# A change to a kernel

A Trainium2 kernel in raw Bass. Each change is traced through the code before it is run; then its result is given, and at the end why.

## The inputs

From the reference program:

~~~python
D_MODEL = 1024
BATCH = 1
SEQ = 1024
DEPTH = 1
D_MIX = D_MODEL
D_POOL = D_MIX // 2
POOL_WINDOWS = (2, 4, 8, 16)
N_POOL_GROUPS = len(POOL_WINDOWS)
POOL_GROUP = D_POOL // N_POOL_GROUPS
HEAD_DIM = 64
D_ATTN = D_MIX - D_POOL
N_HEADS = D_ATTN // HEAD_DIM
N_KV_HEADS = 2
GQA_GROUP = N_HEADS // N_KV_HEADS
D_KV = N_KV_HEADS * HEAD_DIM
WINDOW = 128
BLOCK = 128
IN_WIDTHS = (D_POOL, D_POOL, D_ATTN, D_KV, D_KV, D_ATTN)
D_IN = sum(IN_WIDTHS)
EPS = 1e-6
NEG_INF = -1e30
CHUNK = 64
Q_BLOCK = 128
H_FOX = 8
H_CHK = 8
W_FOX = H_FOX * HEAD_DIM
W_CHK = H_CHK * HEAD_DIM
LEFT_CHUNKS = 8
MAX_REL = 128
N_REL = 2 * MAX_REL + 1
N_BRANCH = 2
D_FF = 4 * D_MODEL
NEG = -1e30
N_IN = 3 * W_FOX + H_FOX + 3 * W_CHK + N_BRANCH * D_MODEL
SPLITS = tuple(np.cumsum([W_FOX, W_FOX, W_FOX, H_FOX, W_CHK, W_CHK, W_CHK]).tolist())
_drawn_inputs = setup_inputs
def setup_inputs(seed=0):
    out = dict(first_inputs(seed))
    for name, value in second_inputs(seed + 1).items():
        if name != "x":
            out[name + "_2"] = value
    return out
def setup_inputs(seed=0):
    import zlib
    import numpy as np
    out = dict(_drawn_inputs(seed))
    spreads = {}
    factors = {'attn_sinks': 5.432,
     'norm1_2': 8.0,
     'rel_bias_2': 3.264,
     'norm2_2': 3.597,
     'final_norm_2': 2.673}
    for name, (base, spread) in spreads.items():
        noise = np.random.default_rng([zlib.crc32(name.encode()), seed]).standard_normal(out[name].shape)
        drawn = base * np.exp(spread * noise) if base else spread * noise
        out[name] = __import__('jax').numpy.asarray(drawn.astype(out[name].dtype))
    for name, factor in factors.items():
        out[name] = (out[name] * factor).astype(out[name].dtype)
    return out
~~~

## The kernel

This version passes the check below. Parts that the changes do not touch are left out, as marked.

~~~python
import concourse.bass as bass
from concourse import mybir
from contextlib import ExitStack
F32 = mybir.dt.float32
F32R = mybir.dt.float32r
ALU = mybir.AluOpType
ACT = mybir.ActivationFunctionType
EPS = 1e-6
# ... lines 9 to 22 stand in the diff
    def __init__(self, plan, engine, name, urgency, unit=1, slack=0):
        self.engine, self.name, self.urgency, self.unit = engine, name, urgency, unit
        self.slack = slack
        self.steps = []
        self.sem = plan.scope.enter_context(plan.nc.semaphore(name))
        plan.streams.append(self)
    def __call__(self, cost, emit, *after):
        flat, todo = [], list(after)
        while todo:
            a = todo.pop(0)
            if isinstance(a, (list, tuple)):
                todo = list(a) + todo
            elif a is not None:
                flat.append(a)
        s = Step(self, self.unit * (len(self.steps) + 1), cost, emit, flat)
        self.steps.append(s)
        return s
class Plan:
# ... lines 41 to 43 left out
    def merge(self):
        steps = [s for st in self.streams for s in st.steps]
        for s in steps:
            s.late = s.urgency
        best = None
        for n in range(ROUNDS):
            queues = self.forward(n > 0)
            end = max(s.done for s in steps if s.stream.unit == 1)
            if best is None or end < best[0]:
# ... lines 53 to 55 left out
    def backward(self, queues, end):
        users = {}
        last = {}
        for e, q in queues.items():
            for i, s in enumerate(q):
                users.setdefault(s, [])
                if i + 1 < len(q) and e == "tensor":
                    users[s].append((q[i + 1], 0))
                elif s.value < s.stream.unit * len(s.stream.steps):
                    users[s].append((s.stream.steps[s.value // s.stream.unit], 0))
                for d in s.after:
                    users.setdefault(d, []).append((s, delay(d.stream.engine, e) + s.stream.slack))
        for s in sorted(users, key=lambda s: -s.begin):
            done = min([u.late - gap for u, gap in users[s]], default=end)
            s.late = done - (s.cost + 2500 if s.stream.unit == 16 else s.cost)
    def forward(self, ranked):
        queues = {e: [] for e in ("tensor", "vector", "scalar", "gpsimd", "sync")}
        free = dict.fromkeys(queues, 0.0)
        by = {e: [s for s in self.streams if s.engine == e] for e in queues}
        at = {s.name: 0 for s in self.streams}
        wire = port = 0.0
        left = sum(len(s.steps) for s in self.streams)
        for s in self.streams:
            for st in s.steps:
                st.begin = st.done = None
        while left:
            best = None
            for e, streams in by.items():
                mine = None
                for s in streams:
                    i = at[s.name]
# ... lines 87 to 93 stand in the diff
                        t = max(t, d.done + delay(d.stream.engine, e) + s.slack)
                    if st.shared:
                        t = max(t, port - 130)
                    rank = st.late if ranked else st.urgency
                    if mine is None or (t, rank) < mine[:2]:
                        mine = (t, rank, s.name, st, s)
                if mine and (best is None or mine[0] < best[0]):
                    best = (mine[0], e, mine[3], mine[4])
            if best is None:
                stuck = [(s.name, at[s.name], [(d.stream.name, d.value) for d in s.steps[at[s.name]].after
                                               if d.done is None])
                         for s in self.streams if at[s.name] < len(s.steps)]
                raise ValueError("no step can begin: %r" % stuck[:12])
            t, e, st, s = best
            st.begin = t
            if st.shared:
                port = t + st.cost
            if s.unit == 16:
                wire = max(wire, t + 1600) + st.cost
                st.done = wire + 900
                free[e] = t + 430
            else:
                st.done = t + st.cost
                free[e] = st.done
            at[s.name] += 1
            queues[e].append(st)
            left -= 1
        return queues
    def emit(self, engine, queue):
        seen = {}
        for st in queue:
            for d in st.after:
                if seen.get(d.stream.name, 0) < d.value:
                    engine.wait_ge(d.stream.sem, d.value)
                    seen[d.stream.name] = d.value
            st.emit(engine).then_inc(st.stream.sem, st.stream.unit)
def delay(source, sink):
    return 260 if sink == "tensor" else 200 if source == "tensor" or source == sink else 140
class Ring:
    def __init__(self, n):
        self.n, self.next, self.users = n, 0, [[] for _ in range(n)]
    def take(self):
        i = self.next % self.n
        self.next += 1
        old, self.users[i] = self.users[i], []
        return i, old
    def free(self, i, *steps):
        self.users[i] = [s for s in steps if s is not None]
# ... lines 142 to 145 left out
def act(n):
    return 95 + 0.83 * n
def dve_shared(n):
    return Shared(75 + 1.04 * n)
# ... lines 150 to 155 left out
def two_block_kernel(nc, xt, w1, wo1, w2, wfa, wba, wbb, wo2, wup, wdn, poolw, vec, alibi, relb,
# ... lines 157 to 159 left out
    oad = nc.dram_tensor("oa_scratch", (4, 128, 1024), F32, kind="Internal").ap()
    obd = nc.dram_tensor("ob_scratch", (4, 128, 1024), F32, kind="Internal").ap()
    gd = nc.dram_tensor("gate_scratch", (16, 128, 1024), F32, kind="Internal").ap()
    cd = nc.dram_tensor("c_scratch", (64, 128), F32, kind="Internal").ap()
    x2d = nc.dram_tensor("x2_scratch", (2, 128, 8, H), F32, kind="Internal").ap()
    fd = nc.dram_tensor("f_scratch", (7, 128, 14, H), F32, kind="Internal").ap()
    fsd = nc.dram_tensor("fs_scratch", (2, 128, 4, H), F32, kind="Internal").ap()
    with ExitStack() as scope:
        P = Plan(nc, scope)
# ... lines 169 to 190 left out
        Hh, Hl = named["Hh"], named["Hl"]
        Wh = sb(scope, "Wh", [128, 2, 1024], F32R)
        Wl = sb(scope, "Wl", [128, 2, 1024], F32R)
        Wr = sb(scope, "Wr", [128, 3, 1024])
# ... lines 195 to 226 left out
        T = named
        xa, C, y, xb, xe = T["xa"], T["C"], T["y"], T["xb"], T["xe"]
        acc, hb = T["acc"], T["hb"]
        def ps(name):
            return scope.enter_context(nc.psum_tensor(name, [128, H], F32))
        S = [ps("S%d" % i) for i in range(2)]
        TB = [ps("T%d" % i) for i in range(2)]
        PV = ps("PV")
        DB = [ps("D%d" % i) for i in range(3)] + S
        s_ring, t_ring, d_ring, pv_ring = Ring(2), Ring(2), Ring(3), Ring(1)
        ident = cst[:, 0:128]
        ones = cst[:, 128:256]
        pe_norm = Stream(P, "tensor", "pe_norm", 0)
# ... lines 240 to 245 left out
        a_sq = Stream(P, "scalar", "act_squares", 1)
# ... lines 247 to 251 left out
        a_w = Stream(P, "scalar", "act_weights", 5)
        v_norm = Stream(P, "vector", "dve_norm", 0)
# ... lines 254 to 261 left out
        v_w = Stream(P, "vector", "dve_weights", 5)
# ... lines 263 to 265 left out
        d_w = [Stream(P, "sync", "dma_w%d" % i, 2, 16) for i in range(3)]
        d_x = [Stream(P, "sync", "dma_x%d" % i, 1, 16) for i in range(8)]
# ... lines 268 to 271 left out
        def dma(stream, dst, src, kb, *after):
            return stream(kb * 1024 / 360.0, lambda e: e.dma_start(dst, src), *after)
        def once(name, dst, src, kb, *after, urgency=1):
            return dma(Stream(P, "sync", name, urgency, 16), dst, src, kb, *after)
        raw_ring, w_ring = Ring(3), Ring(2)
        on_pool = [False]
        def split(src, dst_hi, dst_lo, waits, *loads_after, rows=1):
            r, old = raw_ring.take()
            dst = Wr[:, r, :] if rows == 1 else Wr[:, r, :].rearrange("p (n c) -> p n c", n=rows)
            ld = dma(d_w[r], dst, src, 512, old, *loads_after)
            hi = a_w(act(1024), lambda e: e.copy(dst_hi, Wr[:, r, :]), ld, waits)
            sub = g_w if on_pool[0] else v_w
            lo = sub(pool2(1024) if on_pool[0] else dve_shared(1024), lambda e: e.tensor_tensor(
                dst_lo, Wr[:, r, :], dst_hi.bitcast(F32), ALU.subtract), hi, waits)
            raw_ring.free(r, hi, lo)
            return hi, lo
        def weights(src, rows=1):
            w, old = w_ring.take()
            hi, lo = split(src, Wh[:, w, :], Wl[:, w, :], old, rows=rows)
            return w, hi, lo
        def mm_group(out_ap, terms, waits, cost):
            n = len(terms)
            last = None
            for i in range(0, n, 4):
                part = terms[i:i + 4]
                def emit(e, part=part, i=i):
                    for j, (st, mv, _) in enumerate(part):
                        m = e.matmul(out_ap, st, mv, start=(i + j == 0), stop=(i + j == n - 1))
                    return m
                need = [s for t in part for s in t[2]]
                last = pe(cost * len(part), emit, waits if i == 0 else None, need)
            return last
        def product(wslot, hi, lo, kcount, koff, mh, ml, ready, n=H):
            d, old = d_ring.take()
            wh = lambda k: Wh[:, wslot, (koff + k) * 128:(koff + k + 1) * 128]
            wl = lambda k: Wl[:, wslot, (koff + k) * 128:(koff + k + 1) * 128]
            ks = k_order if kcount == 8 else range(kcount)
            terms = [(wh(k), mh(k), ready(k)[0:1] + [hi]) for k in ks]
            terms += [(wh(k), ml(k), ready(k)) for k in ks]
            terms += [(wl(k), mh(k), [lo]) for k in ks]
            return d, mm_group(DB[d][:, 0:n], terms, old, 227 * n // H)
        k_order = list(range(8))
        h_ready = [[None] * 8 for _ in range(2)]
        h_users = [None, None]
        def proj(job, half):
            w, hi, lo = job
            d, t = product(w, hi, lo, 8, 0, lambda k: Hh[:, half, k, :], lambda k: Hl[:, half, k, :],
                           lambda k: h_ready[half][k])
# ... lines 320 to 322 left out
        def flush():
            while later:
                later.pop(0)[1]()
        kept = {}
        def run_jobs(order, evac, keep=()):
            for src, key, halves in order:
                job = kept.pop(key) if key in kept else weights(src)
                if key in keep:
                    kept[key] = job
                for half in halves:
                    d, t = proj(job, half)
                    w_ring.free(job[0], t)
                    for x in later:
                        x[0] -= 1
                    while later and later[0][0] <= 0:
                        later.pop(0)[1]()
                    f = evac(key, half, d, t)
                    if f:
                        later.append(list(f))
        def split_to(hi_ap, lo_ap, src, n, waits, after, pool_lo):
            hi = a_norm(act(n), lambda e: e.copy(hi_ap, src), after, waits)
            lo = (g_w if pool_lo else v_nlo)(pool2(n) if pool_lo else dve_shared(n), lambda e: e.tensor_tensor(
                lo_ap, src, hi_ap.bitcast(F32), ALU.subtract), hi, after)
            return hi, lo
        c_ld = once("dma_cst", cst[:, :], consts[:, 0:256], 128, urgency=0)
# ... lines 348 to 354 stand in the diff
        vt_free = [warm]
        s_ring.free(0, warm)
        mhalf = g_n(300, lambda e: e.memset(sm[:, 12:16], -0.5))
        ms_t = sb(scope, "ms_t", [128, 8])
        rs_t = sb(scope, "rs_t", [128, 8])
# ... lines 360 to 365 stand in the diff
                s = a_sq(act(n), lambda e: e.activation(part, x, ACT.Square), ready, acc_free[half])
            else:
                i, old = hb_ring.take()
                s = a_sq(act(n), lambda e: e.activation(hb[:, i, cs], x, ACT.Square), ready, old)
                s = (add or v_sq)((pool2 if add else dve_shared)(n), lambda e: e.tensor_tensor(
# ... lines 371 to 387 stand in the diff
                    m = e.transpose(into[:, b * 128:b * 128 + 128],
                                    rs_t[:, half * 4 + b:half * 4 + b + 1].broadcast_to([128, 128]), ident)
                return m
            f = pe_norm((b1 - b0) * 109, lambda e: spread(e, bank), c)
            if extra:
                f = pe_norm((b1 - b0) * 109, lambda e: spread(e, extra[0]), c, extra[1])
            acc_free[half] = [a]
            return f
        def to_h(half, k, src, gcol, rs, waits):
            i, old = hb_ring.take()
            a = v_norm(dve(H) + 50, lambda e: e.scalar_tensor_tensor(
                hb[:, i, :], src[:, half, k, :], vc[:, gcol + k:gcol + k + 1], PV[:, :], ALU.mult, ALU.mult),
                rs, old, norm_in, loaded)
            hi = a_norm(act(H), lambda e: e.copy(Hh[:, half, k, :], hb[:, i, :]), a, waits)
            lo = v_nlo(dve_shared(H), lambda e: e.tensor_tensor(Hl[:, half, k, :], hb[:, i, :],
                                                          Hh[:, half, k, :].bitcast(F32), ALU.subtract), hi, waits)
            hb_ring.free(i, hi, lo)
            h_ready[half][k] = [hi, lo]
            return a, lo
        norm_in = []
        xl = [[None] * 4 for _ in range(2)]
        d_x[0].urgency = 0
        for i in range(3):
            d_w[i].urgency = 2 * i + 1
# ... lines 412 to 419 stand in the diff
        v_x = [Stream(P, "vector", "dve_x%d" % i, 4 * i) for i in range(2)]
        hb_ring = Ring(2)
        for half in range(2):
# ... lines 423 to 432 stand in the diff
            rs = rstd(half)
            rsb_ready[half] = a_norm(act(H), lambda e, half=half: e.copy(rsb[:, half, :], PV[:, :]), rs)
            pv_ring.free(0, rsb_ready[half])
        norm1_end = [lo] + rsb_ready
        v_sq.urgency = 0
        hb_ring = Ring(4)
        def scaled(half, d, t):
            return v_ev(dve(H), lambda e: e.tensor_tensor(DB[d][:, :], DB[d][:, :], rsb[:, half, :], ALU.mult), t,
                        rsb_ready[half])
        def cols(half):
            return slice(half * H, half * H + H)
        def q_evac(QQ, half, d, t, waits):
            cs, bank = cols(half), DB[d]
            h0 = a_ev(act(H), lambda e: e.activation(QQ(0)[0:64, cs], bank[0:64, :], ACT.Copy, scale=0.125), t, waits)
            h1 = a_ev(act(H), lambda e: e.activation(QQ(1)[64:128, cs], bank[64:128, :], ACT.Copy, scale=0.125), t)
            l0 = v_ev(dve(H), lambda e: e.scalar_tensor_tensor(
                QQ(0)[64:128, cs], bank[0:64, :], 0.125, QQ(0)[0:64, cs].bitcast(F32), ALU.mult, ALU.subtract), h1)
            l1 = v_ev(dve(H), lambda e: e.scalar_tensor_tensor(
                QQ(1)[0:64, cs], bank[64:128, :], 0.125, QQ(1)[64:128, cs].bitcast(F32), ALU.mult, ALU.subtract), h1)
            d_ring.free(d, l1)
            return [h1, l1]
        def k_evac(K, kset, half, d, t, waits):
            cs, bank = cols(half), DB[d]
            r = [slice(0, 64), slice(64, 128)]
            for h in range(2):
                hi = a_ev(act(H), lambda e, h=h: e.copy(K[r[h], h, 0, cs], bank[r[h], :]), t, waits)
            ends = [hi]
            for h in range(2):
                lo = v_ev(dve(H), lambda e, h=h: e.tensor_tensor(
                    K[r[h], h, 1, cs], bank[r[h], :], K[r[h], h, 0, cs].bitcast(F32), ALU.subtract), hi)
                ends.append(lo)
                ends.append(dma(d_k[kset][half][h], K[r[1 - h], h, :, cs].bitcast(F32), K[r[h], h, :, cs].bitcast(F32),
# ... lines 465 to 467 left out
        def v_copy(d, t, scale=None):
            if scale is not None:
                a = v_ev(dve(H), lambda e: e.tensor_tensor(vt[:, :], DB[d][:, :], rsb[:, scale, :], ALU.mult), t,
                         rsb_ready[scale], vt_free[0])
            else:
                a = a_ev(act(H), lambda e: e.copy(vt[:, :], DB[d][:, :]), t, vt_free[0])
            d_ring.free(d, a)
            return a
        def v_evac(V, half, ready, waits):
            d, old = d_ring.take()
# ... lines 478 to 481 left out
            t = pe(4 * 109, tr, ready, old)
# ... lines 483 to 485 left out
            hi = a_ev(act(H), lambda e: e.copy(dst[:, :, :, 0:64], src), t, waits)
            lo = v_ev(dve(H), lambda e: e.tensor_tensor(dst[:, :, :, 64:128], src,
                                                        dst[:, :, :, 0:64].bitcast(F32), ALU.subtract), hi, waits)
# ... lines 489 to 491 left out
        al = once("dma_alibi", alb[:, :, :], alibi, 1024, xl[1][3])
# ... lines 493 to 498 left out
        def swa_front(qt, b):
# ... lines 500 to 507 left out
            def qk(e):
                for hh in range(2):
                    o = S[si][:, hh * 256 + lo_col:hh * 256 + 256]
                    q = QQs[:, qt % 3, hh, b * 128:b * 128 + 128]
                    ks = slice(b * 128 + 128 - n, b * 128 + 128)
# ... lines 513 to 536 left out
        def swa_back(row):
# ... lines 538 to 557 left out
            _, pvold = pv_ring.take()
# ... lines 559 to 592 left out
        def ev1(key, half, d, t):
# ... lines 594 to 606 left out
            elif kind == "ag":
                s, st = silu2(d, t)
                ct = C[:, half, 4 + i, :]
                f = v_ev(dve_shared(H), lambda e: e.scalar_tensor_tensor(ct, ct, 0.5, tg[:, s, :], ALU.mult, ALU.mult),
                         st, o_done[i, half])
                tg_ring.free(s, f)
                c_done[half, 4 + i] = f
            elif kind == "u":
# ... lines 615 to 621 left out
                cp = v_ev(dve(H), lambda e: e.tensor_tensor(into, DB[d][:, :], rsb[:, half, :], ALU.mult), t,
# ... lines 623 to 627 left out
                for lv in range(g + 1):
                    dst, sh = bufs[lv % 2], 1 << lv
                    off2 = off + sh
                    last = v_ev(dve_shared(528 - off2), lambda e, dst=dst, src=src, off2=off2, off=off, sh=sh:
# ... lines 632 to 635 left out
                if half == 0:
                    m = v_ev(90, lambda e: e.tensor_tensor(pt[:, 0:16], src[:, 16:32], rcp[:, g, :], ALU.mult), waits, rc_ld)
                    v_ev(90, lambda e: e.tensor_tensor(pt[:, 0:16], pt[:, 0:16], uu[:, 16:32], ALU.subtract), m)
                    f = v_ev(dve_shared(496), lambda e: e.scalar_tensor_tensor(
                        pt[:, 16:H], src[:, 32:528], 1.0 / w, uu[:, 32:528], ALU.mult, ALU.subtract), last)
                else:
                    f = v_ev(dve_shared(H), lambda e: e.scalar_tensor_tensor(
                        pt, src[:, 16:528], 1.0 / w, uu[:, 16:528], ALU.mult, ALU.subtract), waits)
# ... lines 644 to 648 left out
        def pool_mix(g, half, s, st):
                m, old = d_ring.take()
                mx = pe(858, lambda e: e.matmul(DB[m][:, :], pwt[:, g * 128:g * 128 + 128], pb[:, half, :],
                                                start=True, stop=True), pooled[g, half], old, pw)
                pb_free[half] = mx
                f = v_ev(dve(H), lambda e: e.scalar_tensor_tensor(
                    C[:, half, g, :], DB[m][:, :], sm[:, 8 + g:9 + g], tg[:, s, :], ALU.mult, ALU.mult),
                    mx, st, hsc, norm1_end)
                d_ring.free(m, f)
                tg_ring.free(s, f)
                c_done[half, g] = f
        pooled, gated = {}, {}
        attn1_end = []
        J = lambda lst: [(w1[n], key, halves) for n, key, halves in lst]
        both = [0, 1]
        first = ((12, ("k", 0)), (8, ("q", 0)), (13, ("v", 0)), (9, ("q", 1)))
        places = ((QQs[:, 2, 0, :], QQs[:, 2, 1, :]), (T["W4"][:, 0, :], T["W4"][:, 1, :]),
# ... lines 666 to 690 stand in the diff
        on_pool[0] = True
        d_ring.n = 5
        d_ring.users += [list(s_ring.users[i]) for i in range(2)]
        together(0, resident[0], resident[1])
        together(0, resident[2])
# ... lines 696 to 701 stand in the diff
        w_ring.free(0, together(1, resident[2]))
        w_ring.free(1, together(1, resident[3]))
        flush()
        for i in range(2):
            s_ring.users[i] = d_ring.users[3 + i]
        d_ring.n = 3
        d_ring.next = 0
        attention1(0)
        attention1(1)
        run_jobs(J([(10, ("q", 2), both)]), ev1)
        attention1(2)
        run_jobs(J([(11, ("q", 3), both)]), ev1)
        attention1(3)
        run_jobs(J([(14 + i, ("ag", i), both) for i in range(3)]), ev1)
        attn1_end[:] = st1["end", 3] + st1["end", 2]
        pw = once("dma_poolw", pwt[:, :], poolw, 256, attn1_end)
        rc_ld = once("dma_counts", rcp[:, :, :], consts[:, 256:320], 32, attn1_end)
# ... lines 719 to 726 left out
        for half in range(2):
            for c in range(4):
                xb_ld[half, c] = dma(d_x[half * 4 + c], xb[:, half, 2 * c:2 * c + 2, :],
                                     xt[half, :, 2 * c:2 * c + 2, :], 512, attn1_end, xb_ld.get((half, c - 1)))
        k_order[:] = [4, 5, 6, 0, 1, 2, 3, 7]
        for half in range(2):
            old = h_users[half]
            for i, k in enumerate(k_order):
                h_ready[half][k] = list(split_to(Hh[:, half, k, :], Hl[:, half, k, :], C[:, half, k, :], H,
                                                 old, c_done[half, k], i % 3 == 1))
        y_ready = {}
        def ev2(n, half, d, t):
            cp = a_ev(act(H), lambda e: e.copy(y[:, half, n, :], DB[d][:, :]), t, h_ready[half][n], h_ready[half][7], h_ready[half][k_order[4]])
            d_ring.free(d, cp)
            y_ready[half, n] = cp
            squares(half, n, y, [cp] + attn1_end)
        def residual_and_norm(half):
            rs = rstd(half)
            xs = []
            for k in range(8):
                yk, xk = y[:, half, k, :], xb[:, half, k, :]
                a = v_norm(dve(H) + 50, lambda e, k=k, yk=yk: e.scalar_tensor_tensor(
                    yk, yk, vc[:, G_POST + k:G_POST + k + 1], PV[:, :], ALU.mult, ALU.mult), rs, y_ready[half, k])
                b = v_res(dve_shared(H), lambda e, yk=yk, xk=xk: e.tensor_tensor(xk, xk, yk, ALU.add), a, xb_ld[half, k // 2])
                xs.append(b)
            pv_ring.free(0, a)
            sp = dma(d_s[half], x1d[half], xb[:, half, :, :], 2048, xs[-1])
            for k in range(8):
                squares(half, k, xb, xs[k])
            rs = rstd(half)
            for k in range(8):
                a, lo = to_h(half, k, xb, G_N1, rs, h_users[half])
            pv_ring.free(0, a)
            return sp, [b, a, lo, h_ready[half][7][0]], xs[-1]
        for half in range(2):
            on_pool[0] = False
            run_jobs([(wo1[n], n, [half]) for n in range(8)], ev2)
            if half == 0:
                x1_spill0, _, y0_end = residual_and_norm(0)
# ... lines 766 to 773 left out
        def forget_weights():
            r, rold = raw_ring.take()
            w, wold = w_ring.take()
            ld = dma(d_w[r], Wr[:, r, 0:64], wfa, 32, rold)
# ... lines 778 to 784 left out
        def forget_proj(job, half):
            w, Wf, ready = job
# ... lines 787 to 795 left out
        def forget_cumulate():
            _, old = pv_ring.take()
# ... lines 798 to 842 left out
        def head_bias(hd):
            s = hd % 2
            if hd < 8:
                ld = dma(d_nb[s], nb[:, s, :],
# ... lines 847 to 849 left out
            ld = dma(d_nb[s], nb[:, s, 384:640], relb[h], 128, nb_free[s])
# ... lines 851 to 855 left out
        def row_front(hd, qb, bias):
# ... lines 857 to 859 left out
            k0 = 0 if fox else max(0, qb - 4)
# ... lines 861 to 907 left out
        def pair_back(hd, j, rows):
# ... lines 909 to 925 left out
            _, pvold = pv_ring.take()
            n_mm = 2 * len(blocks)
            done = 0
# ... lines 929 to 1014 left out
        def gates(ids, waits=None):
            def ev(i, half, d, t):
                if waits is None:
# ... lines 1018 to 1023 left out
                if waits is None:
# ... lines 1025 to 1045 left out
        def load_o(which, src, waits):
            for i in range(4):
                o_ready[which, i] = split(src[i], oh[:, i, :], ol[:, i, :], waits, list(o_spill[which, i].values()))
# ... lines 1049 to 1065 left out
        def operand(src, kn, *ready):
            i, old = wq.take()
            wh, wl = wslot(Wh, i, kn), wslot(Wl, i, kn)
# ... lines 1069 to 1077 left out
        def weight_sums(jobs, cut, kn, which):
# ... lines 1079 to 1083 left out
            cost = pool2(128 * kn)
# ... lines 1085 to 1100 left out
        def group(classes, evac, spare=None):
# ... lines 1102 to 1112 left out
            for p, bk in early_order if spare else all_order if len(source) == 7 else one_class_order:
                if p not in source:
                    continue
                src, ready = source[p]
# ... lines 1117 to 1120 left out
                bank = spare if bk == 3 else banks[set_n][bk]
                first = bk not in begun
                begun.add(bk)
                wh, wl = wslot(Wh, w, kn), wslot(Wl, w, kn)
# ... lines 1125 to 1128 left out
                for i in range(0, len(terms), 4):
                    part = terms[i:i + 4]
                    def emit(e, part=part, i=i, n=len(terms), bank=bank, first=first):
                        for j, (st, mv, _) in enumerate(part):
                            m = e.matmul(bank[:, :], st, mv, start=first and i + j == 0, stop=i + j == n - 1,
                                         skip_group_check=not first)
                        return m
# ... lines 1136 to 1164 left out
        def load_gate(i, *waits):
            ld = dma(d_gl[i % 4], gate_place(i)(i % 8, slice(0, 1024)), gd[i], 512, gate_end[i, 0], gate_end[i, 1],
# ... lines 1167 to 1174 left out
        place = {"T1": (0, 0), "T3": (1, 0), "T2": (1, 1), "T4": (0, 1)}
# ... lines 1176 to 1178 left out
        for k in range(4):
            ld = dma(d_o4[k], o_raw[:, k, :], oad[k], 512, att_end, list(o_spill[0, k].values()))
# ... lines 1181 to 1184 left out
        for name, k0 in (("B11", 0), ("B21", 2), ("B22", 2)):
            slot_ready[name] = o_split[k0:k0 + 2]
        for name, (half, j) in place.items():
# ... lines 1188 to 1214 left out
        def branch_evac(n0):
# ... lines 1216 to 1225 left out
            def evac(p, bank, t):
# ... lines 1227 to 1242 left out
                i, dst, key = (2, u3, "u3") if p == 5 else (1, u2, "u2")
# ... lines 1244 to 1299 left out
        for half in both:
# ... lines 1301 to 1304 left out
        for half in range(2):
# ... lines 1306 to 1336 left out
        for half in range(2):
# ... lines 1338 to 1357 left out
        for name, half, k0 in (("B11", 0, 0), ("B21", 0, 4), ("B12", 1, 0), ("B22", 1, 4)):
# ... lines 1359 to 1470 left out
        def fill(src, kn, after):
# ... lines 1472 to 1477 left out
            ready = []
# ... lines 1479 to 1510 left out
        def reload(half, c, after):
            ld = dma(d_x[half * 4 + c], xe[:, half, 2 * c:2 * c + 2, :], x2d[half, :, 2 * c:2 * c + 2, :], 512,
# ... lines 1513 to 1517 left out
        for st in d_w4:
# ... lines 1519 to 1533 left out
        def down_evac(n0, par, have):
# ... lines 1535 to 1544 left out
            def evac(p, bank, t):
                b = bank[:, :]
                if p == 1:
                    s["p1"] = a_ev(act(H), lambda e: e.copy(p1t, b), t, p1_old[par])
                    p1_old[par] = [add_p1(1, n0 + 1), add_p1(0, n0 + 1)]
                    if 6 not in have:
                        p1_old[par].append(add_p1(1, n0))
                    return s["p1"]
                if p == 6:
                    f = [add(1, n0, b, t)]
                    if 1 in have:
                        p1_old[par].append(add_p1(1, n0))
# ... lines 1557 to 1576 left out
        def next_chunk(which, at):
            c, kn, p0 = chunks[at]
            sent = [s for g in range(p0, p0 + kn) for s in f_spill[g]]
            for i, p in enumerate(classes[which]):
                late = std_done[min(5 + i, 7)] if at == 0 and which == 1 else None
                name = fill(fd[p - 1, :, p0:p0 + kn, :], kn, [sent, late])
                if p in now[which]:
                    unused.append(now[which][p])
                now[which][p] = name
        for step in range(18):
            at = {}
            for which in (5, 1):
                n, j = divmod(step - lag[which], 4)
                if 0 <= n < 4:
                    at[which] = n
                    if j == 0:
                        next_chunk(which, n)
            if 5 not in at and std[1] is None:
                unused += [now[5][p] for p in classes[5]]
                std[1] = fill(fsd[1], 4, [fs_spill[1, f] for f in range(4)])
            j = step % 4
            parts = []
            for n in sorted(set(at.values()), reverse=True):
                c, kn, _ = chunks[n]
                jobs = [raw_job(wdn[c, 2 * j + i, :, 1024 - 256 * kn:1024], 256 * kn) for i in range(2)]
                ps = [p for which in at if at[which] == n for p in classes[which]]
                parts.append((jobs, down_cut(kn), kn, ps, {p: now[which][p] for which in at if at[which] == n
                                                           for p in classes[which]}))
            group(parts, down_evac(2 * j, step % 2, [p for part in parts for p in part[3]]))
        to_whole_jobs()
        for half in range(2):
            acc_free[half] = acc_free[half] + raw4.users[3]
        hb_ring = Ring(4)
        for i in range(4):
            hb_ring.users[i] = [s for u in sx_users for s in u]
        d_ring = Ring(5)
        for i in range(5):
            d_ring.users[i] = bank_old[i // 3][i % 3]
        d_ring.next = 3 if group_n[0] % 2 == 1 else 0
        for n in range(8):
# ... lines 1617 to 1623 stand in the diff
        def last_finals(cuts, one, other):
            def scale(k, cs, bank, *after):
                xk = xe[:, 1, k, cs]
                return v_fin(dve(cs.stop - cs.start), lambda e: e.scalar_tensor_tensor(
                    xk, xk, vc[:, G_FIN + k:G_FIN + k + 1], bank[:, cs], ALU.mult, ALU.mult), after)
            acc_free[1] = sums_done[cuts[0].start]
            rs0 = rstd(1, cuts[0], *one)
# ... lines 1631 to 1637 stand in the diff
                    store(1, k - 1, k + 1, cuts[0], a)
            cs = cuts[1]
            n = cs.stop - cs.start
            spread = acc[:, 1, 0:n]
            cp = a_q(act(n), lambda e: e.copy(spread, PV[:, cs]), rs1, sums_done[0], rs0)
            done = [g_q(pool2(n), lambda e, xk=xe[:, 1, k, cs]: e.tensor_tensor(xk, xk, spread, ALU.mult), cp, x_add[1, k])
                    for k in range(2)]
            for k in range(2, 8):
                a = scale(k, cs, other[0], rs1)
# ... lines 1647 to 1654 stand in the diff
            for k in range(8):
                xk = xe[:, half, k, :]
                a = v_fin(dve(H), lambda e, xk=xk, k=k: e.scalar_tensor_tensor(
                    xk, xk, vc[:, G_FIN + k:G_FIN + k + 1], PV[:, :], ALU.mult, ALU.mult), rs)
                if k % 2 == 1:
                    store(half, k - 1, k + 1, every, a)
# ... lines 1661 to 1666 stand in the diff
        quarters = (slice(0, H // 2), slice(H // 2, H))
        spare = unused.pop(0)
        sh, sl = (x.rearrange("p (j k) h -> p j (k h)", j=2) for x in slots[spare])
        places = [(Wh[:, i, :], Wl[:, i, :]) for i in (w_ring.next % 2, 1 - w_ring.next % 2)]
        places += [(sh[:, j, :], sl[:, j, :]) for j in range(2)]
        olds = [w_ring.users[w_ring.next % 2], w_ring.users[1 - w_ring.next % 2], slot_last[spare], slot_last[spare]]
        g_q = Stream(P, "gpsimd", "pool_squares", 1)
        a_q = Stream(P, "scalar", "act_final", 3)
        last_jobs = [split(wdn[0, 2 * n2:2 * n2 + 2, :, 0:512].rearrange("n p c -> p n c"), *places[n2], olds[n2], rows=2)
                     for n2 in range(4)]
        fh, fl = slots[std[1]]
        for cs in quarters:
            for n in range(8):
                d, old = d_ring.take()
                hi, lo = last_jobs[n // 2]
                wh, wl = (x[:, n % 2 * H:n % 2 * H + H].rearrange("p (k f) -> p k f", k=4) for x in places[n // 2])
                terms = [(wh[:, k, :], fh[:, k, cs], slot_ready[std[1]][k][0:1] + [hi]) for k in range(4)]
                terms += [(wh[:, k, :], fl[:, k, cs], slot_ready[std[1]][k]) for k in range(4)]
                terms += [(wl[:, k, :], fh[:, k, cs], [lo]) for k in range(4)]
                t = mm_group(DB[d][:, 0:H // 2], terms, old, 119)
                xk = xe[:, 1, n, cs]
                f = v_ev(dve(H // 2), lambda e, d=d, xk=xk: e.tensor_tensor(xk, DB[d][:, 0:H // 2], xk, ALU.add),
# ... lines 1689 to 1695 stand in the diff
            sums_done[cs.start] = acc_free[1]
        last_finals(quarters, (TB[1], t_ring.users[1]), (TB[0], bank_old[1][2]))
        queues = P.merge()
        written = stores + [x1_spill0, x1_spill1, cstate["spill"]] + [s.steps[-1] for s in d_o + d_g + d_sp]
        with nc.Block() as block:
            @block.tensor
            def _(e):
                P.emit(e, queues["tensor"])
            @block.vector
            def _(e):
                P.emit(e, queues["vector"])
            @block.scalar
            def _(e):
                P.emit(e, queues["scalar"])
            @block.gpsimd
            def _(e):
                P.emit(e, queues["gpsimd"])
            @block.sync
            def _(e):
                P.emit(e, queues["sync"])
                for s in written:
                    e.wait_ge(s.stream.sem, s.value)
# ... lines 1718 to 1729 left out
def layouts(i):
    import numpy as np
    def jobs(w, k=8):
# ... lines 1733 to 1750 left out
    consts = np.concatenate([np.eye(128), np.ones((128, 128)), rows(counts), t[:, None] <= t[None, :]], axis=1)
    a = dict(
        xt=i["x"][0].T.reshape(8, 128, 2, H).transpose(2, 1, 0, 3),
        w1=jobs(i["w_in"][0]),
        wo1=jobs(i["w_out"][0]),
        w2=jobs(np.concatenate([w2[:, :1536], w2[:, 1544:]], axis=1)),
# ... lines 1757 to 1759 left out
        wo2=jobs(i["w_out_2"][0]),
        wup=jobs(i["w_up_2"][0]),
        wdn=np.stack([jobs(w) for w in i["w_down_2"][0].reshape(4, 1024, 1024)]),
# ... lines 1763 to 1772 left out
~~~

## The check

Each version is built for the chip and then run in the instruction-level simulator with its race detector on. The run must end, and the outputs must be finite and agree with the reference within bounds. A version can fail by a data race, a semaphore race, a deadlock, NaN or inf, wrong values, a read of memory that it has not written, or a refusal by the build. The simulator fills memory that was never written with NaN and refuses most reads of bytes that still belong to an earlier tile. The race detector takes semaphore waits and drains, with what follows from them, as order. Queue order serves between TensorE's matmuls and transposes, except in the row-tile case below; on another engine it does not order a compute instruction's write after an earlier compute instruction's read, whatever the distance. It also counts as data races, when nothing orders them, two engines on one PSUM bank and 32-partition quadrant, reads included; two matmuls from different row tiles of one tiling mode into one bank and quadrant; and two Pool instructions in which different Q7 cores both read or both write the same 16 partitions, the cores being counted from each operand's start partition. A wait on an engine's compute instruction covers its earlier compute instructions. Most reads of SBUF or PSUM bytes last written under another tensor's name are refused, padding included.

## Change 1, to the kernel above

~~~diff
--- before.py
+++ after.py
@@ -9,14 +9,14 @@
 NEG = -1e30
 BIG = 3.0e38
 H = 512
-ROUNDS = 4
+ROUNDS = 6
 class Shared(float):
     pass
 class Step:
-    __slots__ = ("shared", "stream", "value", "cost", "emit", "after", "begin", "done", "urgency", "late")
+    __slots__ = ("behind", "shared", "stream", "value", "cost", "emit", "after", "begin", "done", "urgency", "late")
     def __init__(self, stream, value, cost, emit, after):
         self.stream, self.value, self.cost, self.emit, self.after = stream, value, cost, emit, after
-        self.begin = self.done = None
+        self.begin = self.done = self.behind = None
         self.shared = isinstance(cost, Shared)
         self.urgency = stream.urgency
 class Stream:
@@ -87,7 +87,7 @@
                     if i >= len(s.steps):
                         continue
                     st = s.steps[i]
-                    if any(d.done is None for d in st.after):
+                    if any(d.done is None for d in st.after) or st.behind and st.behind.begin is None:
                         continue
                     t = free[e]
                     for d in st.after:
@@ -348,7 +348,7 @@
         loaded = once("dma_vec", vc[:, :], vec, 34, urgency=-1)
         nsink = v_norm(dve(8), lambda e: e.tensor_scalar(sm[:, 0:8], vc[:, SINK:SINK + 8], -1.0, None, ALU.mult), loaded)
         hsc = v_norm(dve(4), lambda e: e.tensor_scalar(sm[:, 8:12], vc[:, PSC:PSC + 4], 0.5, None, ALU.mult), loaded)
-        n_warm = 20
+        n_warm = 12
         z = g_n(500, lambda e: e.memset(vt[:, :], 0.0))
         for i in range(n_warm):
             warm = pe_warm(430 if i < 12 else 215, lambda e: e.matmul(S[0][:, 0:128], vt[:, 0:128], vt[:, 0:128], start=True, stop=True), z)
@@ -360,6 +360,11 @@
         acc_free = [[], []]
         hb_ring = Ring(3)
         every = slice(0, H)
+        def square_alone(half, k, src, ready, cs):
+            i, old = hb_ring.take()
+            s = a_sq(act(cs.stop - cs.start), lambda e: e.activation(hb[:, i, cs], src[:, half, k, cs], ACT.Square), ready, old)
+            hb_ring.free(i, s)
+            return hb[:, i, cs], s
         def squares(half, k, src, ready, cs=every, add=None):
             part, x, n = acc[:, half, cs], src[:, half, k, cs], cs.stop - cs.start
             if k == 0:
@@ -371,17 +376,22 @@
                     part, part, hb[:, i, cs], ALU.add), s, acc_free[half])
                 hb_ring.free(i, s)
             acc_free[half] = [s]
-        def rstd(half, cs=every, bank=PV, old=None, extra=None):
+        def rstd(half, cs=every, bank=PV, old=None, extra=None, alone=None):
             old = pv_ring.take()[1] if old is None else old
             b0, b1 = cs.start // 128, cs.stop // 128
             ms, rs = ms_t[:, half * 4 + b0:half * 4 + b1], rs_t[:, half * 4 + b0:half * 4 + b1]
-            def sums(e):
+            def sums(e, src=acc[:, half, cs], at=0):
                 for b in range(b0, b1):
-                    m = e.matmul(bank[:, b:b + 1], acc[:, half, b * 128:(b + 1) * 128], ones[:, 0:1],
+                    m = e.matmul(bank[:, at + b:at + b + 1], src[:, (b - b0) * 128:(b - b0 + 1) * 128], ones[:, 0:1],
                                  start=True, stop=True)
                 return m
             a = pe_norm((b1 - b0) * 112 + 350, sums, acc_free[half], old, c_ld)
             b = v_norm(100, lambda e: e.tensor_scalar(ms, bank[:, b0:b1], 1.0 / 1024, EPS, ALU.mult, ALU.add), a)
+            if alone:
+                x, squared = alone
+                a = pe_norm((b1 - b0) * 112 + 350, lambda e: sums(e, x, 4), squared, b)
+                b = v_norm(100, lambda e: e.scalar_tensor_tensor(ms, bank[:, 4 + b0:4 + b1], 1.0 / 1024, ms, ALU.mult, ALU.add),
+                           a, b)
             c = g_n(1050, lambda e: e.tensor_tensor(rs, ms, sm[:, 12:12 + b1 - b0], ALU.pow), b, mhalf)
             def spread(e, into):
                 for b in range(b0, b1):
@@ -412,8 +422,11 @@
         for half in range(2):
             for c in range(4):
                 d_x[half * 4 + c].urgency = 4 * half + (2 if c else 0)
-                xl[half][c] = dma(d_x[half * 4 + c], xa[:, half, 2 * c:2 * c + 2, :],
-                                  xt[half, :, 2 * c:2 * c + 2, :], 512)
+                if half + c:
+                    ld = dma(d_x[half * 4 + c], xa[:, half, 2 * c:2 * c + 2, :], xt[half, :, 2 * c:2 * c + 2, :], 512)
+                    xl[half][c] = [ld, ld]
+                else:
+                    xl[0][0] = [once("dma_first%d" % k, xa[:, 0, k, :], xt[0, :, k, :], 256, urgency=k) for k in range(2)]
                 d_x[half * 4 + c].urgency = 1
         rsb, rsb_ready = T["rsb"], [None, None]
         a_x = [Stream(P, "scalar", "act_x%d" % i, 4 * i) for i in range(2)]
@@ -423,10 +436,10 @@
             v_sq.urgency = 4 * half
             for c in range(4):
                 for k in (2 * c, 2 * c + 1):
-                    squares(half, k, xa, xl[half][c])
+                    squares(half, k, xa, xl[half][c][k % 2])
                     g = vc[:, G_PRE + k:G_PRE + k + 1]
                     hi = a_x[half](act(H) + 130, lambda e, k=k, g=g, half=half: e.activation(
-                        Hh[:, half, k, :], xa[:, half, k, :], ACT.Copy, scale=g), xl[half][c], loaded)
+                        Hh[:, half, k, :], xa[:, half, k, :], ACT.Copy, scale=g), xl[half][c][k % 2], loaded)
                     lo = v_x[half](dve_shared(H), lambda e, k=k, g=g, half=half: e.scalar_tensor_tensor(
                         Hl[:, half, k, :], xa[:, half, k, :], g, Hh[:, half, k, :].bitcast(F32), ALU.mult, ALU.subtract), hi)
                     h_ready[half][k] = [hi, lo]
@@ -666,25 +679,46 @@
                   (Wh[:, 0, :], Wl[:, 0, :]), (Wh[:, 1, :], Wl[:, 1, :]))
         def together(half, *jobs):
             banks_ = [d_ring.take() for _ in jobs]
-            for k in range(0, 8, 2):
+            for ks in ((0,), (1,), (2, 3), (4, 5), (6, 7)):
                 for (wh, wl, hi, lo, key), (d, old) in zip(jobs, banks_):
                     for n, (W, X, wr) in enumerate(((wh, Hh, hi), (wh, Hl, hi), (wl, Hh, lo))):
-                        def emit(e, k=k, n=n, W=W, X=X, d=d):
-                            for j in (k, k + 1):
+                        def emit(e, ks=ks, n=n, W=W, X=X, d=d):
+                            for j in ks:
                                 m = e.matmul(DB[d][:, :], W[:, j * 128:j * 128 + 128], X[:, half, j, :],
                                              start=(j + n == 0), stop=(j == 7 and n == 2))
                             return m
-                        t = pe(454, emit, [h_ready[half][j][n == 1] for j in (k, k + 1)], wr, old)
+                        t = pe(227 * len(ks), emit, [h_ready[half][j][n == 1] for j in ks], wr[ks[0] > 1], old)
             h_users[half] = t
             for (wh, wl, hi, lo, key), (d, old) in zip(jobs, banks_):
                 f = ev1(key, half, d, t)
                 if f:
                     later.append(list(f))
             return t
+        slices = []
+        def sliced(jobs, parts):
+            took = [raw_ring.take() for _ in jobs]
+            his, los = [[] for _ in jobs], [[] for _ in jobs]
+            for a, b in parts:
+                for i, (src, wh, wl) in enumerate(jobs):
+                    r, old = took[i]
+                    raw = Wr[:, r, a:b]
+                    if a == 0:
+                        ld = once("dma_slice%d" % i, raw, src[:, a:b], (b - a) / 2, old)
+                        slices.append(ld)
+                    else:
+                        ld = dma(d_w[r], raw, src[:, a:b], (b - a) / 2, old)
+                    his[i].append(a_w(act(b - a), lambda e, a=a, b=b, raw=raw, wh=wh: e.copy(wh[:, a:b], raw), ld))
+                    los[i].append(v_w(dve_shared(b - a), lambda e, a=a, b=b, raw=raw, wh=wh, wl=wl: e.tensor_tensor(
+                        wl[:, a:b], raw, wh[:, a:b].bitcast(F32), ALU.subtract), his[i][-1]))
+            for i, (r, old) in enumerate(took):
+                raw_ring.free(r, his[i][-1], los[i][-1])
+            return list(zip(his, los))
         a_w.urgency = v_w.urgency = 1
         resident = []
+        opened = sliced([(w1[n], *place) for (n, key), place in zip(first[:2], places)], ((0, 256), (256, 1024)))
         for (n, key), (wh, wl) in zip(first, places):
-            resident.append((wh, wl, *split(w1[n], wh, wl, None), key))
+            hi, lo = opened.pop(0) if opened else ([step, step] for step in split(w1[n], wh, wl, None))
+            resident.append((wh, wl, hi, lo, key))
         a_w.urgency = v_w.urgency = 5
         for i in range(3):
             d_w[i].urgency = 2
@@ -696,6 +730,10 @@
         together(0, resident[3])
         flush()
         together(1, resident[0])
+        opening = [xl[0][0][0], loaded, slices[0], xl[0][0][1], slices[1], xl[0][1][0],
+                   d_w[0].steps[0], d_w[1].steps[0], xl[0][2][0], xl[0][3][0], c_ld, d_w[2].steps[0]]
+        for first_one, second in zip(opening, opening[1:]):
+            second.behind = first_one
         st1["freed"] = together(1, resident[1])
         for i in range(4):
             spr.users[i] = [st1["freed"]]
@@ -1617,7 +1655,10 @@
             squares(0, n, xe, x_add[0, n])
             sums_done[0] = acc_free[0]
         stores = []
-        def store(half, k0, k1, cs, *after):
+        def store(half, k0, k1, cs, *after, by=None):
+            if by:
+                stores.append(dma(by, out[half, :, k0:k1, cs], xe[:, half, k0:k1, cs], (cs.stop - cs.start) * (k1 - k0) / 2, after))
+                return
             s = d_out[len(stores) % len(d_out)]
             stores.append(dma(s, out[half, :, k0:k1, cs], xe[:, half, k0:k1, cs], (cs.stop - cs.start) * (k1 - k0) / 2,
                               after, stores[-len(d_out):][:1] if len(stores) >= len(d_out) else None))
@@ -1631,7 +1672,7 @@
             first_three = [scale(k, cuts[0], one[0], rs0) for k in range(3)]
             store(1, 0, 2, cuts[0], first_three[1])
             acc_free[1] = sums_done[cuts[1].start]
-            rs1 = rstd(1, cuts[1], *other, extra=(PV, pv_ring.take()[1]))
+            rs1 = rstd(1, cuts[1], *other, extra=(PV, pv_ring.take()[1]), alone=alone)
             for k in range(3, 8):
                 a = scale(k, cuts[0], one[0], v_norm.steps[-1])
                 if k % 2 == 1:
@@ -1647,8 +1688,8 @@
                 if k in (3, 5):
                     store(1, k - 1, k + 1, cs, a)
                 elif k > 5:
-                    store(1, k, k + 1, cs, a)
-            store(1, 0, 2, cs, done)
+                    store(1, k, k + 1, cs, a, by=d_act[1] if k == 6 else None)
+            store(1, 0, 2, cs, done, by=d_act[0])
         def final(half):
             acc_free[half] = sums_done[0]
             rs = rstd(half)
@@ -1661,6 +1702,7 @@
             return a
         v_fin = Stream(P, "vector", "dve_final", 1)
         d_out = [Stream(P, "sync", "dma_out%d" % i, 0, 16) for i in range(12)]
+        d_act = [Stream(P, "scalar", "dma_last%d" % i, 9, 16) for i in range(2)]
         v_fin.urgency = 4
         pv_ring.free(0, final(0))
         v_fin.urgency = 1
@@ -1689,7 +1731,10 @@
                          t, x_add[1, n])
                 d_ring.free(d, f)
                 x_add[1, n] = f
-                squares(1, n, xe, f, cs, g_q if cs.start == 0 else None)
+                if cs.start and n == 7:
+                    alone = square_alone(1, n, xe, f, cs)
+                else:
+                    squares(1, n, xe, f, cs, g_q if cs.start == 0 else None)
                 if cs.start and n < 2:
                     x_add[1, n] = a_q(act(H // 2) + 60, lambda e, n=n, xk=xk: e.activation(
                         xk, xk, ACT.Copy, scale=vc[:, G_FIN + n:G_FIN + n + 1]), f, a_sq.steps[-1])
~~~

### Trace

1. Hunks in the diff's order.
 - `ROUNDS` goes from 4 to 6, and `Step` gains `behind`.
 - `forward` holds a step until its `behind` has begun.
 - `n_warm` goes from 20 to 12 (PE writes to S[0]).
 - New `square_alone` writes an `hb` slot from `xe`.
 - `rstd` gains `alone`: a second sums group in bank columns 4+b and a second `ms` step.
 - `xl` entries become two-element lists; the first x chunk arrives by two `once` DMAs.
 - `together` uses k groups 0, 1, 2-3, 4-5, 6-7 and picks `wr[ks[0] > 1]`.
 - New `sliced` loads jobs 12 and 8 in column parts 0:256 and 256:1024.
 - New `opening` chains twelve DMAs by `behind`.
 - `store` gains `by`; two last stores go on the scalar queue through `d_act`.
 - The last quarter's n = 7 uses `square_alone`.

2. `behind` and `ROUNDS`. Could the gate stall the planner? Each `forward` resets `begin`, and the chain starts at `xl[0][0][0]`, a `once` step with no `after`. `loaded`, `slices[0]`, `slices[1]`, `c_ld` and the x loads are first steps of their own streams with no printed predecessor. `sliced` takes raw slots 0 and 1, so `d_w[0].steps[0]` and `d_w[1].steps[0]` are the 256:1024 parts, with empty `old`. The next `split` takes slot 2, giving `d_w[2].steps[0]`; the fourth job returns to slot 0 and is `d_w[0].steps[1]`. No stream has a later step ahead of a chained one. The queues are appended in one global order that respects `after`, so emitted waits cannot form a cycle. The gate adds no data order and none is needed, since each consumer waits on its own load.

3. Warm-up. `warm` is still the last of the 12 matmuls; `vt_free = [warm]` and `s_ring.free(0, warm)` hold. The same queue writes one bank, and the memset `z` precedes it.

4. x loads. `once("dma_first%d" % k, xa[:, 0, k, :], ...)` covers k = 0 and 1; chunks 1 to 3 cover k = 2 to 7. For k = 0 `squares` waits `xl[0][0][0]`, for k = 1 `xl[0][0][1]`; for k = 7 `xl[half][3][1]` is the chunk load itself. The other printed use, `dma_alibi` after `xl[1][3]`, goes through the flattening in `Stream.__call__`. `d_x[0]` makes its first step later, for `xb`, at value 16, consistent with `unit * (len + 1)`.

5. `sliced`. Job 12: `raw = Wr[:, 0, 0:256]` loaded by `dma_slice0`, hi by `a_w`, lo by `v_w` after hi; then job 8 in slot 1; then columns 256:1024 of both. Does any part read the other part's load? hi part 1 waits its own `d_w[r]` step, and lo waits that hi. Do the lambdas bind late? `a, b, raw, wh, wl` are defaults. `raw_ring.free` keeps only the last hi and lo, but the earlier ones are in the same streams, and a wait on a later instruction of an engine covers them. Slot 0's reload waits both.

6. Unpacking. `hi, lo = opened.pop(0) if opened else ([step, step] for step in split(...))` yields lists of two in both branches. For job 12, index 0 covers columns 0:256, which is k = 0 and 1; index 1 covers k = 2 to 7. `ks[0] > 1` is False for (0,) and (1,), True for the rest. For ks = (2,3) the columns 256:512 lie in part 1.

7. `together` accumulation. First matmul j = 0, n = 0 has `start`; j = 0, n = 1 and j = 1, n = 0 do not; j = 7, n = 2 stops. Each bank receives 24 matmuls, and two jobs interleave in different banks. Each emit waits on `h_ready[half][j][n == 1]` for its own j. The n = 2 group reads Hh, whose hi wait was already made by n = 0 on the same engine.

8. `alone` in `rstd`. The first `sums` indexes `src[:, (b - b0) * 128...]` over `acc[:, half, cs]`, the same bytes as before. For `cuts[1]`, b = 2, 3: columns 2:4 of TB[0], read by the first `v_norm` into ms_t 6:8. The second sums waits `squared, b`, so the PE write cannot meet the VectorE read of that bank. It writes columns 6:8. Does its `start` harm columns 2:4? The Trainium skill's PSUM page says `first_mm` clears bits, not data, and the first values are already consumed. The second `v_norm` computes bank/1024 + ms with one PSUM input and one SBUF input, after `a, b`; EPS enters once. The pow waits the new `b`. The transposes overwrite columns 256:512 after the pow, so after both reads.

9. Does acc hold eight squares or seven? In the second quarter n = 0 to 6 go through `squares`; n = 7 goes to `hb[:, i, 256:512]`. `sums_done[256]` ends at n = 6, and `alone` supplies the eighth. `hb_ring.free(i, s)` names the activation and not the PE reader: can a later take overwrite the slot? n = 7 of the last quarter is the last take, and `last_finals` takes none. The `hb` dtype declaration is left out; `hb` is used without bitcast as an ordinary float operand elsewhere, like `acc`.

10. The write of `xe[:, 1, 7, 256:512]` by `scale` follows `rs1`, which follows the second sums, which follows the square's read. `scale(k, cuts[0], one[0], v_norm.steps[-1])` now waits on the later `v_norm` step; that step needs nothing from `v_fin`, so no cycle. TB[1] readiness follows since rs0's transposes precede rs1's sums in `pe_norm`.

11. Stores. `final(0)` prints four stores, lengths 0 to 3. `last_finals`: lengths 4 to 7 for the first quarter, 8 and 9 for k = 3, 5, 10 by `d_act[1]`, 11 on `d_out[11]`, 12 by `d_act[0]`. No `d_out` store is made at length 12 or more, so the stream lookback never meets a foreign stream. ACT may issue a plain HWDGE copy. Each `d_act` stream has one step, waits the writer (`a`, or the `g_q` pair), and appears in `stores`, so sync waits for 16. Rows 6 and 7 are now separate, and both are covered.

12. Resources. Six semaphores are added (two first, two slice, two last); the total cannot be formed from the printed lines. No SBUF or PSUM tensor is added.

13. Weighing. No printed access is left without a wait, and every accumulation stays complete. The riskiest new access is the second sums into TB[0], closed by its wait on `squared, b`; next is the part index in `together`, closed by `wr[ks[0] > 1]` matching columns 256. What remains is the unseen semaphore total and the hidden dtype of `hb`. The forecast is that the version passes.

Verdict before the run: it passes the check (chance of passing: 86 in 100).

### Result

The version passed the check. It also gave the right result on a Trainium2 chip.

## Why change 1 passed

A near version failed with a data race:

~~~text
PsumBankConflict: PSUM bank conflict (core 0): PE WRITE(T0) and the earlier DVE READ(T0) both use PSUM bank 2, partitions 0-31, and nothing orders them: the earlier instruction is DVE instruction #2466 and engine PE is only synchronized with DVE instructions through #2465.
Prior Instruction I-16201 : DVE TensorScalarPtr wait:S[pe_norm]>=24 out=[dt.float32@ms_t_set+6:[[8, 128], [1, 2]]] in=[dt.float32@T0_set+2:[[512, 128], [1, 2]], 0.0009765625, 0.000001] op0=AluOpType.mult reverse0=False op1=AluOpType.add reverse1=False apply_transpose=False is_tensor_scalar_addr=False is_scalar_tensor_tensor=False is_tensor_tensor_scan=False negate_second_output=False  update:S[dve_norm]++1
[cut]
~~~

From that version to this one:

~~~diff
--- before.py
+++ after.py
@@ -390,5 +390,5 @@
             if alone:
                 x, squared = alone
-                a = pe_norm((b1 - b0) * 112 + 350, lambda e: sums(e, x, 4), squared)
+                a = pe_norm((b1 - b0) * 112 + 350, lambda e: sums(e, x, 4), squared, b)
                 b = v_norm(100, lambda e: e.scalar_tensor_tensor(ms, bank[:, 4 + b0:4 + b1], 1.0 / 1024, ms, ALU.mult, ALU.add),
                            a, b)
~~~

The place most easily broken is the second sum group in `rstd` when `alone` is given. For the last quarter the bank is TB[0], the T0 of the message. The first `v_norm` reads columns 2:4 of it into `ms_t` columns 6:8. The second `sums(e, x, 4)` then writes columns 6:8 of the same bank from TensorE.

The columns differ, but the check counts two engines on one bank and 32-partition quadrant as a race unless something orders them. The Trainium skill's PSUM page states the same unit, bank × quadrant, and reports that disjoint columns still collide on the chip.

The line that holds is `a = pe_norm((b1 - b0) * 112 + 350, lambda e: sums(e, x, 4), squared, b)`. Its `b` is the first `v_norm` step, so TensorE waits for that read to finish.

The near version has only `squared`. Its message names a PE write to T0 against the earlier DVE read of T0 at offset 2, and says PE is synchronized with DVE only through #2465 while the read is #2466. `squared` is a ScalarE step that itself waits for a VectorE add, which is likely how PE learned of the earlier instructions but not of this one. The later `v_norm` waits on `a, b`, so the write precedes its read.

The trace in hindsight. Step 8 decided it: it named the TensorE write against the VectorE read of one bank, and closed it with `squared, b`, the very wait that the near version lacks.

Step 4 is false in "The other printed use, `dma_alibi`": `opening` also uses five `xl` entries. Step 11 is false in "Rows 6 and 7 are now separate": the earlier `store(1, k, k + 1, cs, a)` under `elif k > 5` already stored them singly; only the issuing queue of row 6 changed.

Steps 9 and 12 left open the `hb` declaration and the semaphore total, both in left-out lines; the passing build and run settle them for this version.

To carry over. When a second TensorE group is put into a PSUM bank and 32-partition quadrant whose first result another engine reads, check that the new matmul is ordered after that read, by a wait on it or by what follows from other waits, even where the columns are disjoint.
